# A change to a kernel

A Trainium2 kernel in Tile. Each change is traced through the code before it is run; then its result is given, and at the end why.

## The inputs

From the reference program:

~~~python
D_MODEL = 1024
BATCH = 1
SEQ = 512
DEPTH = 1
DEC_BATCH = 8
DEC_SEQ = 8
PAST_LEN = 4096
PAGE_SIZE = 128
CONV_W = 4
N_BRANCH = 3
EPS = 1e-6
RG_WIDTH = D_MODEL // 2
RG_BLOCKS = 8
RG_BLOCK = RG_WIDTH // RG_BLOCKS
RG_C = 8.0
S5_WIDTH = D_MODEL // 2
S5_GROUP = 16
S5_GROUPS = S5_WIDTH // S5_GROUP
S5_STATE = 64
GDN_HEADS = 4
GDN_DK = 128
GDN_DV = 128
GDN_QK = GDN_HEADS * GDN_DK
GDN_V = GDN_HEADS * GDN_DV
QKV_WIDTH = 2 * GDN_QK + GDN_V
GDN_CHUNK = 64
D_FF = ((8 * D_MODEL + 3 * 256 - 1) // (3 * 256)) * 256
N_IN = 2 * RG_WIDTH + S5_WIDTH + QKV_WIDTH + GDN_V + 2 * GDN_HEADS + N_BRANCH * D_MODEL
kernel_name = "hybrid_rglru_s5_gdn_decode_step"
_first_inputs = setup_inputs
_narrow_inputs = setup_inputs
~~~

## The kernel

This version passes the check below. Parts that the changes do not touch are left out, as marked.

~~~python
import math
from contextlib import ExitStack
import concourse.bass as bass
import concourse.tile as tile
from concourse import mybir
from concourse._compat import with_exitstack
F32 = mybir.dt.float32
F32R = mybir.dt.float32r
I32 = mybir.dt.int32
AF = mybir.ActivationFunctionType
OP = mybir.AluOpType
PSUM = bass.MemoryType.PSUM
DRAM = bass.MemoryType.DRAM
D = 1024
NT = 576
NP = 512
NB = 8
NTS = 8
NH = 288
# ... lines 20 to 22 left out
EPS = 1e-6
PADW = 3 + NP + NB * (3 + NTS)
CW = PADW - 3
SOFF = 3 + NP
# ... lines 27 to 32 stand in the diff
               ("rg_cw", 16), ("rg_cb", 4), ("rg_ba", 4), ("rg_bx", 4), ("rg_lam", 4), ("rg_h0", 32),
               ("glu_b", 4), ("gdn_cw", 48), ("nw", 1), ("a_log", 4), ("dt_b", 4),
               ("s5_d", 32), ("s5_are", 48), ("s5_aim", 48), ("s5_ldt", 48),
# ... lines 36 to 41 left out
for _k, _w in (("ident", 128), ("tri", 128), ("ones", 128), ("lvl", 7 * 128), ("tris", 64), ("bones", 64),
               ("bsel", 8), ("sgn", 2)):
    CON[_k] = (_n, _w)
    _n += _w
NCON = _n
IDX = {"rgx": 0, "rgg": 4, "u": 8, "q": 12, "k": 16, "v": 20, "z": 24, "gate": 28}
@with_exitstack
# ... lines 49 to 61 stand in the diff
        cnt[0] += 1
        return f"{s}_{cnt[0]}"
    def dump(name, ap):
        if dbg and name in dbg:
            SY.dma_start(dbg[name], ap)
# ... lines 67 to 69 left out
    def P(k):
        a, w = PAR[k]
        return par[:, a:a + w]
    def C(k):
        a, w = CON[k]
        return con[:, a:a + w]
    ident, tri, ones = C("ident"), C("tri"), C("ones")
    lvl = C("lvl").rearrange("p (l n) -> p l n", l=7)
    def small(sp, w, tag, dt=F32):
        return sp.tile([128, w], dt, name=nm(tag), tag=f"c_{tag}_{w}")
    def rsqrt_cols(sp, dst, src, n, pr, scale, eps, post=1.0):
# ... lines 81 to 85 left out
        V.tensor_scalar(v, src, scale, eps, op0=OP.mult, op1=OP.add)
        V.tensor_scalar(t, v.bitcast(I32), 1, None, op0=OP.logical_shift_right)
# ... lines 88 to 97 left out
        V.tensor_scalar(r, x, coefs[0], None, op0=OP.mult)
        for c in coefs[1:]:
            V.scalar_tensor_tensor(r, r, c, x, op0=OP.add, op1=OP.mult)
    def exp_cols(sp, dst, src, n, em1=None, alloc=None):
# ... lines 102 to 105 left out
        V.tensor_scalar(k, k, 12582912.0, None, op0=OP.subtract)
# ... lines 107 to 109 left out
        V.tensor_scalar(e.bitcast(I32), k, 127.0, 8388608.0, op0=OP.add, op1=OP.mult)
# ... lines 111 to 113 left out
        V.scalar_tensor_tensor(dst, r, 1.0, e, op0=OP.add, op1=OP.mult)
# ... lines 115 to 120 left out
        V.tensor_scalar(a, e, 2.0, None, op0=OP.add)
        V.reciprocal(a, a)
        V.tensor_tensor(z, e, a, op=OP.mult)
        V.tensor_tensor(a, z, z, op=OP.mult)
        horner(e, a, [1.0 / (2 * j + 1) for j in range(8, 0, -1)])
        V.scalar_tensor_tensor(z, e, 1.0, z, op0=OP.add, op1=OP.mult)
        V.tensor_scalar(a, src, 0.0, None, op0=OP.max)
        V.scalar_tensor_tensor(dst, z, 2.0, a, op0=OP.mult, op1=OP.add)
    KC = 4
    def wload(src, n):
        raw = wp.tile([128, n, 128], F32, name=nm("wr"), tag="wr", bufs=2)
        SY.dma_start(raw, src)
        out = []
        for a in range(0, n, KC):
# ... lines 135 to 142 stand in the diff
        n, k0 = len(x), 0
        for hi, lo, c in ws:
            for half in range(2):
                acc = ps[:, half, 0:NH]
                sl = slice(half * NH, half * NH + NH)
                for k in range(c):
                    xh, xl = x[k0 + k]
                    PE.matmul(acc, hi[:, k, :], xh[:, sl], start=k0 + k == 0, stop=False)
                    PE.matmul(acc, hi[:, k, :], xl[:, sl], start=False, stop=False)
                    PE.matmul(acc, lo[:, k, :], xh[:, sl], start=False, stop=k0 + k == n - 1)
            k0 += c
    def mmps(name="mm"):
        return psm.tile([128, 2, 512], F32, name=nm(name), tag="mm")
    def gemm(src, x, n=KT):
        w = wload(src, n)
        ps = mmps()
        mm3(ps, w, x)
        return ps
    def pv(ps):
        return ps[:, :, 0:NH]
    def tv(t):
        return t[:, 0:NT].rearrange("p (a n) -> p a n", a=2)
    def split(x, pool, tag, scale=None):
        if pool is None:
            hi, lo = T("brh", F32R)[:, :NT], T("brl", F32R)[:, :NT]
        else:
            hi = pool.tile([128, NT], F32R, name=nm(tag + "h"), tag=tag + "h")
            lo = pool.tile([128, NT], F32R, name=nm(tag + "l"), tag=tag + "l")
        if scale is None:
            S.activation(hi, x, AF.Copy)
            V.tensor_tensor(lo, x, hi.bitcast(F32), op=OP.subtract)
        else:
# ... lines 175 to 194 stand in the diff
            n *= d_
        v = t[:, 0:n]
        if len(dims) == 1:
            return v
        ax = "abcd"[:len(dims)]
        return v.rearrange("p (" + " ".join(ax) + ") -> p " + " ".join(ax),
                           **{a_: d_ for a_, d_ in zip(ax, dims)})
# ... lines 202 to 208 stand in the diff
    for k in range(KT):
        t = T("x")
        SY.dma_start(t[:, :NT], i["x"][:, k, :])
        xs.append(t)
        if k == 0:
            SY.dma_start(par, i["par"])
    ss = T("ss")
    for k in range(KT):
        if k == 0:
            S.activation(ss[:, :NT], xs[0][:, :NT], AF.Square)
        else:
            sq = T("sq")
            S.activation(sq[:, :NT], xs[k][:, :NT], AF.Square)
            V.tensor_tensor(ss[:, :NT], ss[:, :NT], sq[:, :NT], op=OP.add)
    rps = rows_of_rsqrt(cp, ss, 1.0 / D, EPS)
    h = []
    for k in range(KT):
        V.scalar_tensor_tensor(tv(xs[k]), tv(xs[k]), P("g_pre")[:, k:k + 1], pv(rps), op0=OP.mult, op1=OP.mult)
        h.append(split(xs[k][:, :NT], hp, "h"))
    def w_in(idx):
# ... lines 229 to 242 stand in the diff
    for n in range(5):
        w = 128 if n < 4 else 64
        PE.transpose(cps[:w, 8 * n:8 * n + 8], abr[0:8, 128 * n:128 * n + w], ident[0:8, 0:8])
    abc = cp.tile([128, 5, 8], F32, name="abcs")
# ... lines 247 to 251 left out
    V.tensor_scalar(beta, beta, 0.5, 0.5, op0=OP.mult, op1=OP.add)
# ... lines 253 to 264 left out
    for hd in range(4):
# ... lines 266 to 271 left out
    egl = cp.tile([128, 4, 4], F32, name="egl")
    S.activation(egl, cps[:, 32:48].rearrange("p (n c) -> p n c", c=4), AF.Exp)
    egls = cp.tile([128, 4, 8], F32, name="egls")
# ... lines 275 to 299 left out
        return y
    def two_part(t):
        return t[:, 0:NP], t[:, SOFF:SOFF + 11 * NB].rearrange("p (b t) -> p b t", t=11)[:, :, 0:NTS]
# ... lines 303 to 308 stand in the diff
        ps = w_in(IDX["u"] + m)
        u = T("u")
        uv = u[:, 0:NT].rearrange("p (j c) -> p j c", j=8)
# ... lines 312 to 318 stand in the diff
    NM = 4 * NS
    NE = NM + 80
    lt = {}
    for k in ("t1", "t2", "t3", "cr", "ci"):
        lt[k] = sp.tile([128, NS], F32, name="s5_" + k)
    are, aim = P("s5_are"), P("s5_aim")
    dts = sp.tile([128, NS], F32, name="s5_dt")
    exp_cols(sp, dts, P("s5_ldt"), NS)
    def S5T(name, *dims):
        return cut(sp5.tile([128, SW], F32, name=nm(name), tag="S"), dims)
# ... lines 329 to 334 left out
    exp_cols(sp, ee, ar, NM, em1=em, alloc=S5T)
    th = S5T("s5th", NE)
# ... lines 337 to 344 left out
    cs = S5T("s5cs", NE)
    V.tensor_scalar(nn, th, 2.0 / math.pi, 12582912.0, op0=OP.mult, op1=OP.add)
    V.tensor_scalar(nn, nn, 12582912.0, None, op0=OP.subtract)
# ... lines 348 to 352 left out
    V.tensor_tensor(x2, th, th, op=OP.mult)
    horner(sn, x2, [(-1.0) ** j / math.factorial(2 * j + 1) for j in range(5, 0, -1)])
    V.scalar_tensor_tensor(sn, sn, 1.0, th, op0=OP.add, op1=OP.mult)
    horner(cs, x2, [(-1.0) ** j / math.factorial(2 * j) for j in range(6, 0, -1)])
    V.tensor_scalar(th, nn, 0.25, 12582912.0, op0=OP.mult, op1=OP.add)
    V.tensor_scalar(th, th, 12582912.0, None, op0=OP.subtract)
    V.scalar_tensor_tensor(nn, th, -4.0, nn, op0=OP.mult, op1=OP.add)
    V.scalar_tensor_tensor(x2, nn, -1.0, nn, op0=OP.mult, op1=OP.min)
    V.scalar_tensor_tensor(nn, x2, 2.0, nn, op0=OP.add, op1=OP.mult)
    V.tensor_scalar(x2, x2, 1.0, None, op0=OP.add)
    t_ = S5T("s5t", NE)
    cm = S5T("s5cm", NE)
    V.tensor_tensor(t_, sn, nn, op=OP.mult)
    V.tensor_tensor(cm, cs, x2, op=OP.mult)
    V.tensor_tensor(cm, cm, t_, op=OP.subtract)
    V.scalar_tensor_tensor(cm, x2, -1.0, cm, op0=OP.add, op1=OP.add)
    V.tensor_tensor(t_, sn, x2, op=OP.mult)
    V.scalar_tensor_tensor(sn, cs, 1.0, nn, op0=OP.add, op1=OP.mult)
    V.tensor_tensor(sn, sn, t_, op=OP.add)
    V.tensor_scalar(cs, cm, 1.0, None, op0=OP.add)
# ... lines 373 to 376 left out
    V.tensor_tensor(dn, are, are, op=OP.mult)
    V.tensor_tensor(tq, aim, aim, op=OP.mult)
    V.tensor_tensor(dn, dn, tq, op=OP.add)
    V.reciprocal(dn, dn)
    V.tensor_tensor(lt["cr"], n1, are, op=OP.mult)
    V.tensor_tensor(tq, n2, aim, op=OP.mult)
    V.tensor_tensor(lt["cr"], lt["cr"], tq, op=OP.add)
    V.tensor_tensor(lt["cr"], lt["cr"], dn, op=OP.mult)
    V.tensor_tensor(n2, n2, are, op=OP.mult)
    V.tensor_tensor(n1, n1, aim, op=OP.mult)
    V.tensor_tensor(n2, n2, n1, op=OP.subtract)
# ... lines 388 to 391 left out
    for a in range(4):
        sl = slice(NS * a, NS * a + NS)
# ... lines 394 to 411 left out
    for a in range(6):
# ... lines 413 to 421 left out
        V.tensor_tensor(et[1][:, :, b:2 * b], e1, e2, op=OP.subtract)
    r8 = sp.tile([128, 16], F32, name="s5_r8")
    V.tensor_copy(r8, ee[:, NM - 16:NM])
    sgn = C("sgn")
# ... lines 426 to 445 stand in the diff
        V.tensor_tensor(bb[:, 0], bb[:, 0], t1, op=OP.add)
        V.tensor_tensor(t1, bc4[:, 0], col("ci"), op=OP.mult)
        V.tensor_tensor(bb[:, 1], bc4[:, 1], col("cr"), op=OP.mult)
        V.tensor_tensor(bb[:, 1], bb[:, 1], t1, op=OP.subtract)
        V.tensor_scalar(bc4[:, 2], bc4[:, 2], sgn[:, 1:2], None, op0=OP.mult)
        V.tensor_scalar(bc4[:, 3], bc4[:, 3], -1.0, None, op0=OP.mult)
        for a in range(2):
# ... lines 453 to 470 left out
            g_ = S5T("gm", 4, 128)
            gm.append(g_)
            tps = pss.tile([128, 4, 128], F32, name=nm("gtp"), tag="sm")
            for b_ in range(4):
                PE.transpose(tps[:, b_, :], bl[:, b_].rearrange("p d h -> p (d h)"), ident)
            S.activation(g_, tps, AF.Copy)
            kps = pss.tile([128, 4, 128], F32, name=nm("ktp"), tag="sm")
            for b_ in range(4):
                PE.matmul(kps[:, b_, :], brep[:, b_].rearrange("p d h -> p (d h)"),
# ... lines 480 to 486 stand in the diff
            xpv = xp[:, 0:288].rearrange("p (g c) -> p g c", c=72)
            for b_ in range(4):
                g = 2 * b_ + a
                PE.matmul(xpv[:, b_, :], gm[g // 4][:, g % 4, :], x[:, g, :], start=True, stop=True)
# ... lines 491 to 496 left out
        t1 = S5T("zt1", 4, 64)
        t2 = S5T("zt2", 4, 64)
        V.tensor_tensor(t1, er, Xr, op=OP.mult)
        V.tensor_tensor(t2, ei, Xi, op=OP.mult)
        V.tensor_tensor(z[:, 0], t1, t2, op=OP.subtract)
        t1 = S5T("zt1", 4, 64)
        t2 = S5T("zt2", 4, 64)
        V.tensor_tensor(t1, er, Xi, op=OP.mult)
        V.tensor_tensor(t2, ei, Xr, op=OP.mult)
        V.tensor_tensor(z[:, 1], t1, t2, op=OP.add)
        zs = S5T("zs", 2, 4, 64)
# ... lines 508 to 513 left out
        st = S5T("st", 8, 72)
        stv = st.rearrange("p (q e) c -> p e q c", e=2)
        G.memset(st[:, :, 0:1], 0.0)
        for ri in range(2):
            t1 = S5T("zt1", 4, 64)
# ... lines 519 to 522 left out
            for e in range(2):
                pr = slice(64 * e, 64 * e + 64)
# ... lines 525 to 528 left out
        for ri in range(2):
            t1 = sp.tile([128, 4, 8], F32, name=nm("ft1"), tag="ft1")
# ... lines 531 to 537 left out
        for a in range(2):
            yp = pss.tile([128, 512], F32, name=nm("s5yp"), tag="sm")
            ypv = yp[:, 0:288].rearrange("p (g c) -> p g c", c=72)
            for b_ in range(4):
                g = 4 * a + b_
                PE.matmul(ypv[:, b_, :], tm[:, g, :], x[:, g, :], start=True, stop=False)
                PE.matmul(ypv[:, b_, :], cl[g // 4][:, g % 4, 1:9, :].rearrange("p d h -> p (d h)"), st[:, g, :],
                          start=False, stop=True)
            V.tensor_tensor(y[:, 4 * a:4 * a + 4, :], y[:, 4 * a:4 * a + 4, :], ypv, op=OP.add)
        sq = S5T("s5sq", 8, 72)
# ... lines 548 to 554 stand in the diff
    softplus_cols(cp, spc, nl_, 4)
    rc = cp.tile([128, 4, 4], F32, name="rgc")
    V.tensor_scalar(rc[:, 0, :], spc, 2.0, None, op0=OP.mult)
    V.tensor_scalar(rc[:, 1, :], spc, -4.0, None, op0=OP.mult)
    V.tensor_scalar(rc[:, 2, :], P("rg_ba"), 0.5, None, op0=OP.mult)
    V.tensor_scalar(rc[:, 3, :], P("rg_bx"), 0.5, None, op0=OP.mult)
    hout = cp.tile([128, 4, 9], F32, name="hout")
    def gelu2(t, x, sq):
        S.activation(sq, x, AF.Square)
        V.tensor_scalar(sq, sq, 0.044715, 1.0, op0=OP.mult, op1=OP.add)
        V.tensor_tensor(sq, sq, x, op=OP.mult)
        S.activation(sq, sq, AF.Tanh, scale=math.sqrt(2.0 / math.pi))
        V.scalar_tensor_tensor(t, sq, 1.0, x, op0=OP.add, op1=OP.mult)
    def rg(m):
        ps = w_in(IDX["rgx"] + m)
# ... lines 570 to 593 stand in the diff
        V.tensor_scalar(a_, a_, -1.0, 1.0, op0=OP.mult, op1=OP.add)
        S.activation(th, th, AF.Sqrt)
        V.scalar_tensor_tensor(ti, ti, 1.0, xc[:, :NT], op0=OP.add, op1=OP.mult)
        V.scalar_tensor_tensor(th, a_, 1.0, th, op0=OP.add, op1=OP.mult)
        V.scalar_tensor_tensor(ti, ti, 0.5, th, op0=OP.mult, op1=OP.mult)
# ... lines 599 to 602 left out
        V.tensor_tensor(bv, bv, t8, op=OP.add)
        V.memset(av, 0.0)
        hh = T("rh")
        V.tensor_tensor_scan(hh[:, :NT], a_, ti, 0.0, op0=OP.mult, op1=OP.add)
        G.tensor_copy(hout[:, m, 0:1], hh[:, NP - 1:NP])
        G.tensor_copy(hout[:, m, 1:9], hh[:, NP:NT].rearrange("p (b t) -> p b t", t=NTS)[:, :, NTS - 1])
# ... lines 609 to 618 stand in the diff
            ps = w_in(IDX["gate"] + 8 * b + m)
            t = T("gt")
            S.activation(tv(t), pv(ps), AF.Tanh, scale=0.5)
            ps = mmps()
            mm3(ps, wload(i[name][m // 2][:, 4 * (m % 2):4 * (m % 2) + 4, :], 4), y)
            if not acc or len(acc) <= m:
                a = ap_.tile([128, NT], F32, name=nm("acc"), tag="acc")
                acc.append(a)
                dst = a
            else:
                dst = T("mt")
            if perm:
                for half in range(2):
                    f = lambda t_: t_[:, 0:NT].rearrange("p (c j) -> p j c", j=8)[:, 4 * half:4 * half + 4, :]
                    V.scalar_tensor_tensor(f(dst), f(t), 1.0, ps[:, half, 0:NH].rearrange("p (j c) -> p j c", j=4),
                                           op0=OP.add, op1=OP.mult)
            else:
# ... lines 636 to 659 stand in the diff
            pad = pad_in(ps, P("gdn_hist")[:, 24 * s:24 * s + 24], 4 + s)
            w = P("gdn_cw")[:, 4 * s:4 * s + 4]
            y = conv(pad, [w[:, a:a + 1] for a in range(4)], 0.0)
            t = T("sl")
            S.activation(t[:, :CW], y[:, :CW], AF.Tanh, scale=0.5)
            dst = kqe[:, 0, :] if nme == "k" else T(nme + "2")[:, :NT]
            tp_, ts_ = two_part(t)
            yp_, ys_ = two_part(y)
            V.scalar_tensor_tensor(dst[:, 0:NP], tp_, 1.0, yp_, op0=OP.add, op1=OP.mult)
            V.scalar_tensor_tensor(dst[:, NP:NT].rearrange("p (b t) -> p b t", t=NTS), ts_, 1.0, ys_,
                                   op0=OP.add, op1=OP.mult)
            out.append(dst)
# ... lines 672 to 699 stand in the diff
            return r
        kq = BB("kq", 2, NT)
        r = rows(cc[:, 0, :], ident)
# ... lines 703 to 719 stand in the diff
                            op0=OP.subtract, op1=OP.min)
        V.tensor_scalar(dts, rs[:64, 128:192], gc[:64, 4, hd:hd + 1], 0.0, op0=OP.subtract, op1=OP.min)
        S.activation(dt, dt, AF.Exp)
        S.activation(dts, dts, AF.Exp)
# ... lines 724 to 730 stand in the diff
                n = 2 * a + b
                sl = slice(128 * n, 128 * n + 128)
                PE.matmul(kp[:, b], k2[:, sl], kq[:, :, sl], start=True, stop=True)
            for b in range(2):
# ... lines 735 to 748 stand in the diff
                PE.transpose(tps[:, n, :], src[:, 128 * n:128 * n + 128], ident)
            V.tensor_tensor(dst[:, 0:4, :], tps, cl[:, 0:4, None].to_broadcast([128, 4, 128]), op=OP.mult)
        tps = pss.tile([128, 4, 128], F32, name=nm("tpss"), tag="sm")
# ... lines 752 to 774 stand in the diff
                    m = min(2, cnt_ - a)
                    pp = pss.tile([128, 2, 2, 128], F32, name=nm("pp"), tag="sm")
                    for b in range(m):
                        n = a + b
# ... lines 779 to 883 stand in the diff
    def post(psf, scale, eps, gname, alloc, emit):
        ss_, mx = None, []
        for m in range(8):
            ps = psf(m)
# ... lines 888 to 890 left out
            sq = T("sq")
# ... lines 892 to 896 left out
        rps = rows_of_rsqrt(tp, ss_, scale, eps)
# ... lines 898 to 912 left out
    ss = T("ss")
    for k in range(KT):
        if k == 0:
            S.activation(ss[:, :NT], x1[0], AF.Square)
        else:
            sq = T("sq")
            S.activation(sq[:, :NT], x1[k], AF.Square)
            V.tensor_tensor(ss[:, :NT], ss[:, :NT], sq[:, :NT], op=OP.add)
    rps = rows_of_rsqrt(tp, ss, 1.0 / D, EPS)
# ... lines 922 to 935 left out
        S.activation(tv(t), pv(pg), AF.Tanh, scale=0.5)
        V.scalar_tensor_tensor(tv(t), tv(t), 1.0, pv(pg), op0=OP.add, op1=OP.mult)
        V.tensor_tensor(tv(t), tv(t), pv(pu), op=OP.mult)
        act.append(split(t[:, :NT], fp, "f"))
    def down(m):
# ... lines 941 to 943 left out
        ps = mmps()
# ... lines 945 to 953 left out
def pack(inp):
# ... lines 955 to 957 left out
    cc = np.ascontiguousarray
# ... lines 959 to 975 left out
    wd = kt(g["ffn_w_down"][0])
    out["w_down"] = cc(wd)
    rw = np.zeros((4, 2, 128, 128), f)
# ... lines 979 to 1001 left out
    def lam(v):
        dup = np.tile(v.T, (2, 1))
        pr = v.reshape(16, 128).T
# ... lines 1005 to 1011 left out
    br, bi = (g[k][0].transpose(1, 0, 2) for k in ("s5_b_re", "s5_b_im"))
# ... lines 1013 to 1015 left out
    s0 = np.stack([g[k][0].reshape(8, 16, 128).transpose(2, 1, 0) for k in ("state_s5_re", "state_s5_im")], 1)
# ... lines 1017 to 1032 left out
    same = r[:, None] // 8 == r[None, :] // 8
# ... lines 1034 to 1042 left out
def unpack(r):
    import numpy as np
    cc = np.ascontiguousarray
# ... lines 1046 to 1050 left out
    s5 = r["s5"].transpose(1, 3, 2, 0).reshape(2, 9, 32, 64)
    gs = r["gdn_s"].transpose(2, 0, 1, 3)
    res = [y[:NP].reshape(1, NP, D), y[NP:].reshape(NB, NTS, D)]
    for sl in (slice(0, 1), slice(1, 9)):
        res += [a[sl][None] for a in (rgc, rgh, s5[0], s5[1], gdc, gs)]
    return tuple(cc(a) for a in res)
# ... lines 1057 to 1072 left out
~~~

## The check

Each version is built for the chip and then run in the instruction-level simulator with its race detector on. The run must end, and the outputs must be finite and agree with the reference within bounds. A version can fail by a data race, a semaphore race, a deadlock, NaN or inf, wrong values, a read of memory that it has not written, or a refusal by the build. The simulator fills memory that was never written with NaN and refuses most reads of bytes that still belong to an earlier tile. Tile gives a tile its slot at its first write; tiles of one tag take their slots in the order in which the code first writes them, while other ready work may be reordered; a deadlock over slots is found when the kernel is built.

## Change 1, to the kernel above

~~~diff
--- before.py
+++ after.py
@@ -27,6 +27,7 @@
 TW = 608
 BW = 1152
 SW = 576
+HIPRI = 20000
 PAR = {}
 _n = 0
 for _k, _w in (("g_pre", 8), ("g_post", 8), ("g_preff", 8), ("g_postff", 8),
@@ -49,13 +50,14 @@
 def hybrid_step(ctx: ExitStack, tc: tile.TileContext, i, o, dbg=None):
     nc = tc.nc
     V, S, G, PE, SY = nc.vector, nc.scalar, nc.gpsimd, nc.tensor, nc.sync
+    DQ = nc.sync
     const = ctx.enter_context(tc.tile_pool(name="const", bufs=1))
     wp = ctx.enter_context(tc.tile_pool(name="wp", bufs=4))
     hp = ctx.enter_context(tc.tile_pool(name="hp", bufs=8))
     ap_ = ctx.enter_context(tc.tile_pool(name="accp", bufs=8))
     tp = ctx.enter_context(tc.tile_pool(name="tp", bufs=1))
     psm = ctx.enter_context(tc.tile_pool(name="psm", bufs=2, space=PSUM))
-    pss = ctx.enter_context(tc.tile_pool(name="pss", bufs=4, space=PSUM))
+    pss = ctx.enter_context(tc.tile_pool(name="pss", bufs=3, space=PSUM))
     dr = ctx.enter_context(tc.tile_pool(name="dr", bufs=1, space=DRAM))
     cnt = [0]
     def nm(s):
@@ -135,8 +137,9 @@
             c = min(KC, n - a)
             hi = wp.tile([128, c, 128], F32R, name=nm("wh"), tag="wh")
             lo = wp.tile([128, c, 128], F32R, name=nm("wl"), tag="wl")
-            S.activation(hi, raw[:, a:a + c, :], AF.Copy)
-            V.tensor_tensor(lo, raw[:, a:a + c, :], hi.bitcast(F32), op=OP.subtract)
+            with tc.high_priority(offset=HIPRI):
+                S.activation(hi, raw[:, a:a + c, :], AF.Copy)
+                V.tensor_tensor(lo, raw[:, a:a + c, :], hi.bitcast(F32), op=OP.subtract)
             out.append((hi, lo, c))
         return out
     def mm3(ps, ws, x):
@@ -175,20 +178,28 @@
             S.activation(hi, x, AF.Copy, scale=scale)
             V.scalar_tensor_tensor(lo, x, scale, hi.bitcast(F32), op0=OP.mult, op1=OP.subtract)
         return hi, lo
-    def rows_of_rsqrt(sp, ss, scale, eps):
+    def rows_of_rsqrt(sp, ss, scale, eps, small_=False):
         cps = pss.tile([128, 512], F32, name=nm("cps"), tag="sm")
         for b in range(6):
             PE.matmul(cps[:96, b:b + 1], ss[:, 96 * b:96 * b + 96], ones[:, 0:1], start=True, stop=True)
         rc = small(sp, 6, "rs_o")
         rsqrt_cols(sp, rc[:96], cps[:96, 0:6], 6, 96, scale, eps)
-        rps = psm.tile([128, 2, 512], F32, name=nm("rows"), tag="mm")
+        if small_:
+            rps = [sr("rows"), sm("rows")]
+        else:
+            full = mmps("rows")
+            rps = [full[:, 0], full[:, 1]]
         for b in range(6):
             a, c = divmod(b, 3)
-            PE.matmul(rps[:, a, 96 * c:96 * c + 96], rc[:96, b:b + 1].to_broadcast([96, 128]), ident[:96, :96],
+            PE.matmul(rps[a][:, 96 * c:96 * c + 96], rc[:96, b:b + 1].to_broadcast([96, 128]), ident[:96, :96],
                       start=True, stop=True)
-        return rps
+        return rps if small_ else full
     def T(name, dt=F32):
         return tp_cur[0].tile([128, TW], dt, name=nm(name), tag="T")
+    def sr(name):
+        return pss.tile([128, 512], F32, name=nm(name), tag="sr", bufs=1)
+    def sm(name):
+        return pss.tile([128, 512], F32, name=nm(name), tag="sm")
     def cut(t, dims):
         n = 1
         for d_ in dims:
@@ -202,7 +213,7 @@
     def TT(name, *dims):
         return cut(T(name), dims)
     mix = ExitStack()
-    tp1 = mix.enter_context(tc.tile_pool(name="tp1", bufs=19))
+    tp1 = mix.enter_context(tc.tile_pool(name="tp1", bufs=17))
     cp = mix.enter_context(tc.tile_pool(name="cp", bufs=1))
     tp_cur = [tp1]
     xs = []
@@ -229,14 +240,17 @@
         return gemm(i["w_in"][idx], h)
     wab = cp.tile([128, 8, 8], F32, name="wab")
     SY.dma_start(wab, i["w_ab"])
-    abh = wp.tile([128, 8, 128], F32R, name="abh", tag="abh", bufs=1)
-    abl = wp.tile([128, 8, 128], F32R, name="abl", tag="abl", bufs=1)
-    G.memset(abh.bitcast(F32), 0.0)
-    G.memset(abl.bitcast(F32), 0.0)
-    V.tensor_copy(abh[:, :, 0:8], wab)
-    V.tensor_tensor(abl[:, :, 0:8], wab, abh[:, :, 0:8].bitcast(F32), op=OP.subtract)
-    ps = psm.tile([128, 2, 512], F32, name="abps", tag="mm")
-    mm3(ps, [(abh[:, 0:4], abl[:, 0:4], 4), (abh[:, 4:8], abl[:, 4:8], 4)], h)
+    wab_s = []
+    for a in range(0, 8, KC):
+        hi = wp.tile([128, KC, 128], F32R, name=nm("abh"), tag="wh")
+        lo = wp.tile([128, KC, 128], F32R, name=nm("abl"), tag="wl")
+        G.memset(hi.bitcast(F32), 0.0)
+        G.memset(lo.bitcast(F32), 0.0)
+        V.tensor_copy(hi[:, :, 0:8], wab[:, a:a + KC, :])
+        V.tensor_tensor(lo[:, :, 0:8], wab[:, a:a + KC, :], hi[:, :, 0:8].bitcast(F32), op=OP.subtract)
+        wab_s.append((hi, lo, KC))
+    ps = mmps("abps")
+    mm3(ps, wab_s, h)
     abr = T("abr")
     S.activation(tv(abr)[0:8], pv(ps)[0:8], AF.Copy)
     cps = pss.tile([128, 512], F32, name="abc", tag="sm")
@@ -303,6 +317,9 @@
     ph1 = ExitStack()
     sp = ph1.enter_context(tc.tile_pool(name="sp", bufs=1))
     sp5 = ph1.enter_context(tc.tile_pool(name="sp5", bufs=14))
+    rp = ph1.enter_context(tc.tile_pool(name="rp", bufs=3))
+    def R(name):
+        return rp.tile([128, NT], F32, name=nm(name), tag="R")
     us = dr.tile([512, 8, 72], F32, name="us")
     ys = dr.tile([512, 8, 72], F32, name="ys")
     def s5_u(m):
@@ -312,7 +329,7 @@
         for half in range(2):
             S.activation(uv[:, :, 36 * half:36 * half + 36], ps[:, half, 0:NH].rearrange("p (c j) -> p j c", j=8),
                          AF.Copy)
-        SY.dma_start(us[128 * m:128 * m + 128].rearrange("p j c -> p (j c)"), u[:, :NT])
+        DQ.dma_start(us[128 * m:128 * m + 128].rearrange("p j c -> p (j c)"), u[:, :NT])
     for m in range(4):
         s5_u(m)
     NS = 48
@@ -426,20 +443,20 @@
     s5o = sp.tile([128, 2, 16, 9], F32, name="s5o")
     def s5_group(m):
         g0 = 8 * m
-        s0p = sp.tile([128, 2, 4, 8], F32, name=nm("s0p"), tag="s0p")
-        SY.dma_start(s0p, i["s5_s0p"][m])
+        s0p = sp.tile([128, 2, 4, 8], F32, name=nm("s0p"), tag="s0p", bufs=2)
+        DQ.dma_start(s0p, i["s5_s0p"][m])
         x = S5T("s5x", 8, 72)
         for j in range(8):
-            SY.dma_start(x[16 * j:16 * j + 16], us[128 * m:128 * m + 128, j, :].rearrange("(g h) c -> h g c", h=16))
-        tm = sp.tile([128, 8, 128], F32, name=nm("tm"), tag="tm")
-        km = sp.tile([128, 8, 128], F32, name=nm("km"), tag="km")
+            DQ.dma_start(x[16 * j:16 * j + 16], us[128 * m:128 * m + 128, j, :].rearrange("(g h) c -> h g c", h=16))
+        tm = sp.tile([128, 8, 128], F32, name=nm("tm"), tag="tm", bufs=2)
+        km = sp.tile([128, 8, 128], F32, name=nm("km"), tag="km", bufs=2)
         G.memset(tm, 0.0)
         gm, cl = [], []
         bc4 = S5T("bc4", 4, 8, 16)
-        SY.dma_start(bc4, i["s5_bc"][m])
+        DQ.dma_start(bc4, i["s5_bc"][m])
         col = lambda k: lt[k][:, g0:g0 + 8, None].to_broadcast([128, 8, 16])
-        bb = sp.tile([128, 2, 8, 16], F32, name=nm("bb"), tag="bb")
-        t1 = sp.tile([128, 8, 16], F32, name=nm("bt1"), tag="bt1")
+        bb = sp.tile([128, 2, 8, 16], F32, name=nm("bb"), tag="bb", bufs=2)
+        t1 = sp.tile([128, 8, 16], F32, name=nm("bt1"), tag="bt1", bufs=2)
         V.tensor_scalar(bc4[:, 1], bc4[:, 1], sgn[:, 0:1], None, op0=OP.mult)
         V.tensor_tensor(t1, bc4[:, 0], col("cr"), op=OP.mult)
         V.tensor_tensor(bb[:, 0], bc4[:, 1], col("ci"), op=OP.mult)
@@ -480,7 +497,7 @@
                           c_[:, b_, 0:8, :].rearrange("p d h -> p (d h)"), start=True, stop=True)
             S.activation(km[:, e4, :], kps, AF.Copy)
         for j in range(8):
-            SY.dma_start(tm[16 * j:16 * j + 16, :, 16 * j:128], km[16 * j:16 * j + 16, :, 0:128 - 16 * j])
+            DQ.dma_start(tm[16 * j:16 * j + 16, :, 16 * j:128], km[16 * j:16 * j + 16, :, 0:128 - 16 * j])
         X = S5T("X", 2, 4, 72)
         for a in range(2):
             xp = pss.tile([128, 512], F32, name=nm("xp"), tag="sm")
@@ -548,7 +565,7 @@
         fl2 = lambda t_: t_.rearrange("p a c -> p (a c)")
         gelu2(fl2(y), fl2(y), fl2(sq))
         for j in range(8):
-            SY.dma_start(ys[128 * m:128 * m + 128, j, :].rearrange("(g h) c -> h g c", h=16), y[16 * j:16 * j + 16])
+            DQ.dma_start(ys[128 * m:128 * m + 128, j, :].rearrange("(g h) c -> h g c", h=16), y[16 * j:16 * j + 16])
     spc = cp.tile([128, 4], F32, name="spc")
     nl_ = cp.tile([128, 4], F32, name="nlam")
     V.tensor_scalar(nl_, P("rg_lam"), -1.0, None, op0=OP.mult)
@@ -570,24 +587,24 @@
         pad = pad_in(ps, P("rg_hist")[:, 24 * m:24 * m + 24], m)
         w = P("rg_cw")[:, 4 * m:4 * m + 4]
         y = conv(pad, [w[:, a:a + 1] for a in range(4)], P("rg_cb")[:, m:m + 1])
-        xc = T("xc")
+        xc = R("xc")
         yp_, ys_ = two_part(y)
         G.tensor_copy(xc[:, 0:NP], yp_)
         G.tensor_copy(xc[:, NP:NT].rearrange("p (b t) -> p b t", t=NTS), ys_)
         gts = []
         rgw = cp.tile([128, 2, 128], F32, name=nm("rgw"), tag="rgw", bufs=2)
-        SY.dma_start(rgw, i["rg_w"][:, 2 * m:2 * m + 2, :])
+        DQ.dma_start(rgw, i["rg_w"][:, 2 * m:2 * m + 2, :])
         for a in range(2):
-            gps = psm.tile([128, 2, 512], F32, name=nm("gps"), tag="mm")
+            t = R("rgt")
             for half in range(2):
-                PE.matmul(gps[:, half, 0:NH], rgw[:, a, :], xc[:, NH * half:NH * half + NH],
-                          start=True, stop=True)
-            t = T("rgt")
-            S.activation(tv(t), pv(gps), AF.Tanh, scale=0.5, bias=rc[:, 2 + a, m:m + 1])
+                hs = slice(NH * half, NH * half + NH)
+                gps = sr("gps")
+                PE.matmul(gps[:, 0:NH], rgw[:, a, :], xc[:, hs], start=True, stop=True)
+                S.activation(t[:, hs], gps[:, 0:NH], AF.Tanh, scale=0.5, bias=rc[:, 2 + a, m:m + 1])
             gts.append(t[:, :NT])
         tr, ti = gts
-        a_ = T("ra")[:, :NT]
-        th = T("rth")[:, :NT]
+        a_ = R("ra")[:, :NT]
+        th = R("rth")[:, :NT]
         S.activation(a_, tr, AF.Exp, scale=rc[:, 1, m:m + 1], bias=rc[:, 1, m:m + 1])
         S.activation(th, tr, AF.Tanh, scale=rc[:, 0, m:m + 1], bias=rc[:, 0, m:m + 1])
         V.scalar_tensor_tensor(a_, a_, 1.0, th, op0=OP.add, op1=OP.mult)
@@ -609,10 +626,10 @@
         ps = w_in(IDX["rgg"] + m)
         gx_ = T("rgx")
         S.activation(tv(gx_), pv(ps), AF.Copy)
-        sq = T("rsq")
+        sq = R("rsq")
         gelu2(gx_[:, :NT], gx_[:, :NT], sq[:, :NT])
         V.tensor_tensor(hh[:, :NT], hh[:, :NT], gx_[:, :NT], op=OP.mult)
-        return split(hh[:, :NT], None, "br")
+        return hh
     acc = []
     def merge(name, b, y, perm=False, ms=range(8)):
         for m in ms:
@@ -636,24 +653,47 @@
                 V.scalar_tensor_tensor(tv(dst), tv(t), 1.0, pv(ps), op0=OP.add, op1=OP.mult)
             if dst is not acc[m]:
                 G.tensor_tensor(acc[m], acc[m], dst[:, :NT], op=OP.add)
-    rg_y = []
+    hb = cp.tile([128, 4], F32, name="hb")
+    V.tensor_scalar(hb, P("glu_b"), 0.5, None, op0=OP.mult)
+    def s5_glu():
+        yl, yg = [], []
+        for m in range(4):
+            t = T("yg")
+            DQ.dma_start(t[:, :NT], ys[128 * m:128 * m + 128].rearrange("p j c -> p (j c)"))
+            yl.append(split(t[:, :NT], None, "br"))
+        for m in range(4):
+            ps = mmps()
+            mm3(ps, wload(i["glu_w"][m // 2][:, 4 * (m % 2):4 * (m % 2) + 4, :], 4), yl)
+            t = T("glt")
+            S.activation(tv(t), pv(ps), AF.Tanh, scale=0.25, bias=hb[:, m:m + 1])
+            y = T("yg")
+            yh, yo = yl[m]
+            G.tensor_tensor(y[:, :NT], yh.bitcast(F32), yo.bitcast(F32), op=OP.add)
+            V.scalar_tensor_tensor(y[:, :NT], t[:, :NT], 1.0, y[:, :NT], op0=OP.add, op1=OP.mult)
+            yg.append(y)
+        return [split(t[:, :NT], None, "br", scale=0.5) for t in yg]
+    rg_h = []
     for m in range(4):
         s5_group(m)
-        rg_y.append(rg(m))
-    SY.dma_start(o["s5"], s5o)
-    SY.dma_start(o["rg_h"], hout)
+        rg_h.append(rg(m))
+    DQ.dma_start(o["s5"], s5o)
+    DQ.dma_start(o["rg_h"], hout)
+    rg_y = [split(t[:, :NT], None, "br") for t in rg_h]
     merge("rg_wo", 0, rg_y)
     ph1.close()
     ph2 = ExitStack()
     gp = ph2.enter_context(tc.tile_pool(name="gp", bufs=1))
-    bp = ph2.enter_context(tc.tile_pool(name="bp", bufs=4))
+    bp = ph2.enter_context(tc.tile_pool(name="bp", bufs=2))
+    g5 = ph2.enter_context(tc.tile_pool(name="g5", bufs=5))
     def BB(name, *dims):
         return cut(bp.tile([128, BW], F32, name=nm(name), tag="B"), dims)
+    def GG(name, *dims):
+        return cut(g5.tile([128, NT], F32, name=nm(name), tag="G"), dims)
     def gdn_qkv(hd):
         out = []
-        kqe = gp.tile([128, 2, NT], F32, name=nm("kqe"), tag="kqe", bufs=2)
-        cols = gp.tile([128, 2, 5], F32, name=nm("rcol"), tag="rcol", bufs=2)
-        sqp = pss.tile([128, 512], F32, name=nm("sqp"), tag="sm")
+        kqe = gp.tile([128, 2, NT], F32, name=nm("kqe"), tag="kqe", bufs=3)
+        cols = gp.tile([128, 2, 5], F32, name=nm("rcol"), tag="rcol", bufs=3)
+        sqs = []
         for j, nme in enumerate(("q", "k", "v")):
             ps = w_in(IDX[nme] + hd)
             s = 4 * j + hd
@@ -672,28 +712,33 @@
             if j < 2:
                 sq = T("sq")
                 S.activation(sq[:, :NT], dst, AF.Square)
-                for n in range(5):
-                    wd = 128 if n < 4 else 64
-                    PE.matmul(sqp[:wd, 8 * j + n:8 * j + n + 1], sq[:, 128 * n:128 * n + wd], ones[:, 0:1],
-                              start=True, stop=True)
-        cs = gp.tile([128, 2, 5], F32, name=nm("csq"), tag="csq", bufs=2)
+                sqs.append(sq)
+        sqp = sm("sqp")
+        for j in range(2):
+            for n in range(5):
+                wd = 128 if n < 4 else 64
+                PE.matmul(sqp[:wd, 8 * j + n:8 * j + n + 1], sqs[j][:, 128 * n:128 * n + wd], ones[:, 0:1],
+                          start=True, stop=True)
+        cs = gp.tile([128, 2, 5], F32, name=nm("csq"), tag="csq", bufs=3)
         V.memset(cs[:, :, 4:5], 1.0)
         V.tensor_copy(cs[:, :, 0:4], sqp[:, 0:16].rearrange("p (j n) -> p j n", n=8)[:, :, 0:4])
         V.tensor_copy(cs[:64, :, 4:5], sqp[:64, 0:16].rearrange("p (j n) -> p j n", n=8)[:, :, 4:5])
         rsqrt_cols(gp, cols.rearrange("p a b -> p (a b)"), cs.rearrange("p a b -> p (a b)"), 10, 128, 1.0, 4 * EPS)
         V.tensor_scalar(cols[:, 0, :], cols[:, 0, :], 128.0 ** -0.5, None, op0=OP.mult)
         return out[0], kqe, out[2], cols
-    def gdn_prep(hd, q2, kqe, v2, cols):
+    def gdn_prep(hd, st_):
+        q2, kqe, v2, cols = gdn_qkv(hd)
+        yield
         k2 = kqe[:, 0, :]
         rq, rk = cols[:, 0, :], cols[:, 1, :]
         bt = beta[:, :, hd]
-        cc = gp.tile([128, 4, 5], F32, name=nm("cc"), tag="cc", bufs=2)
+        cc = gp.tile([128, 4, 5], F32, name=nm("cc"), tag="cc", bufs=3)
         V.tensor_tensor(cc[:, 0, :], bt, rk, op=OP.mult)
         V.scalar_tensor_tensor(cc[:, 1, :], egc[:, :, hd], -1.0, cc[:, 0, :], op0=OP.mult, op1=OP.mult)
         V.tensor_tensor(cc[:, 2, :], kdc[:, :, hd], rk, op=OP.mult)
         V.tensor_scalar(cc[:, 3, :], bt, 0.5, None, op0=OP.mult)
         def rows(src, rhs):
-            r = pss.tile([128, 512], F32, name=nm("rw"), tag="sm")
+            r = sm("rw")
             for n in range(4):
                 PE.matmul(r[:, 128 * n:128 * n + 128], src[:, n:n + 1].to_broadcast([128, 128]), rhs,
                           start=True, stop=True)
@@ -703,17 +748,17 @@
         V.tensor_tensor(kq[:, 0, 0:NP], k2[:, 0:NP], r, op=OP.mult)
         r = rows(rq, ident)
         V.tensor_tensor(kq[:, 1, 0:NP], q2[:, 0:NP], r, op=OP.mult)
-        rs = pss.tile([128, 512], F32, name=nm("rws"), tag="sm")
+        rs = sm("rws")
         for a, (src, rhs) in enumerate(((cc[:64, 0, 4:5], ident[:64, :64]), (rq[:64, 4:5], ident[:64, :64]),
                                         (gcl[:64, 4, hd:hd + 1], C("tris")[:64]))):
             PE.matmul(rs[:, 64 * a:64 * a + 64], src.to_broadcast([64, 128]), rhs, start=True, stop=True)
         V.tensor_tensor(kq[:, 0, NP:], k2[:, NP:], rs[:, 0:64], op=OP.mult)
         V.tensor_tensor(kq[:, 1, NP:], q2[:, NP:], rs[:, 64:128], op=OP.mult)
         gb = rows(gcl[:, 0:4, hd], tri)
-        eg = T("eg")
+        eg = GG("eg", NT)
         S.activation(eg[:, 0:NP], gb, AF.Exp)
         S.activation(eg[:, NP:NT], rs[:, 128:192], AF.Exp)
-        dt = TT("dt", 4, 128)
+        dt = GG("dt", 4, 128)
         dts = gp.tile([64, 64], F32, name=nm("dts"), tag="dts")
         for n in range(4):
             V.tensor_scalar(dt[:, n, :], gb[:, 128 * n:128 * n + 128], gc[:, n, hd:hd + 1], 0.0,
@@ -724,7 +769,8 @@
         G.tensor_tensor(dt, dt, tri[:, None, :].to_broadcast([128, 4, 128]), op=OP.mult)
         G.tensor_tensor(dts, dts, C("tris")[:64], op=OP.mult)
         V.tensor_tensor(kqe[:, 1, :], kq[:, 1, :], eg[:, :NT], op=OP.mult)
-        nq = gp.tile([128, 4, 2, 128], F32, name=nm("nq"), tag="nq", bufs=2)
+        yield
+        nq = gp.tile([128, 4, 2, 128], F32, name=nm("nq"), tag="nq", bufs=3)
         for a in range(2):
             kp = pss.tile([128, 2, 2, 128], F32, name=nm("kp"), tag="sm")
             for b in range(2):
@@ -735,14 +781,15 @@
                 n = 2 * a + b
                 V.scalar_tensor_tensor(nq[:, n], kp[:, b], rk[:, n:n + 1],
                                        dt[:, n, None, :].to_broadcast([128, 2, 128]), op0=OP.mult, op1=OP.mult)
-        nqs = gp.tile([64, 2, 64], F32, name=nm("nqs"), tag="nqs", bufs=2)
-        kp = pss.tile([128, 512], F32, name=nm("kps"), tag="sm")
+        nqs = gp.tile([64, 2, 64], F32, name=nm("nqs"), tag="nqs", bufs=3)
+        kp = sm("kps")
         kpv = kp[:64, 0:128].rearrange("p (a n) -> p a n", a=2)
         PE.matmul(kpv, k2[:, NP:NT], kq[:, :, NP:NT], start=True, stop=True)
         V.scalar_tensor_tensor(nqs, kpv, rk[:64, 4:5], dts[:, None, :].to_broadcast([64, 2, 64]),
                                op0=OP.mult, op1=OP.mult)
-        vb = gp.tile([128, 5, 128], F32, name=nm("vb"), tag="vb", bufs=2)
-        kd = gp.tile([128, 5, 128], F32, name=nm("kd"), tag="kd", bufs=2)
+        yield
+        vb = gp.tile([128, 5, 128], F32, name=nm("vb"), tag="vb", bufs=3)
+        kd = gp.tile([128, 5, 128], F32, name=nm("kd"), tag="kd", bufs=3)
         for dst, src, cl in ((vb, v2, cc[:, 3, :]), (kd, k2, cc[:, 2, :])):
             tps = pss.tile([128, 4, 128], F32, name=nm("tps"), tag="sm")
             for n in range(4):
@@ -752,23 +799,26 @@
         for a, (dst, src, cl) in enumerate(((vb, v2, cc[:, 3, :]), (kd, k2, cc[:, 2, :]))):
             PE.transpose(tps[:64, a, :], src[:, NP:NT], ident)
             V.tensor_scalar(dst[:64, 4, :], tps[:64, a, :], cl[:64, 4:5], None, op0=OP.mult)
+        st_.update(kqe=kqe, cc=cc, nq=nq, nqs=nqs, vb=vb, kd=kd)
+    def gdn_inv(st_):
         def invert(nmat, cnt_, w, levels, tagp):
-            tu = gp.tile([128, 4, 2, 128], F32, name=nm("tu"), tag="tu", bufs=2) if w == 128 else gp.tile([w, cnt_, 2, w], F32, name=nm("stu"), tag="stu", bufs=2)
+            tu = gp.tile([128, 4, 2, 128], F32, name=nm("tu"), tag="tu", bufs=1) if w == 128 else gp.tile([w, cnt_, 2, w], F32, name=nm("stu"), tag="stu", bufs=2)
             mk = lambda l: lvl[:w, l, None, :w].to_broadcast([w, cnt_, w])
-            nl = TT("nl", 4, 128) if w == 128 else gp.tile([w, cnt_, w], F32, name=nm("snl"), tag="snl", bufs=2)
+            nl = GG("nl", 4, 128) if w == 128 else gp.tile([w, cnt_, w], F32, name=nm("snl"), tag="snl", bufs=2)
             G.tensor_tensor(nl, nmat, mk(0), op=OP.mult)
             V.tensor_tensor(tu[:, :, 1, :], ident[:w, None, :w].to_broadcast([w, cnt_, w]), nl, op=OP.subtract)
             tps = pss.tile([128, 4, 128], F32, name=nm("tut"), tag="sm")
             for n in range(cnt_):
                 PE.transpose(tps[:w, n, :w], tu[:, n, 1, :], ident[:w, :w])
             S.activation(tu[:, :, 0, :], tps[:w, 0:cnt_, :w], AF.Copy)
+            yield
             for l in range(1, levels):
-                nl = TT("nl", 4, 128) if w == 128 else gp.tile([w, cnt_, w], F32, name=nm("snl"), tag="snl", bufs=2)
+                nl = GG("nl", 4, 128) if w == 128 else gp.tile([w, cnt_, w], F32, name=nm("snl"), tag="snl", bufs=2)
                 G.tensor_tensor(nl, nmat, mk(l), op=OP.mult)
                 yp = pss.tile([128, 4, 128], F32, name=nm("yp"), tag="sm")
                 for n in range(cnt_):
                     PE.matmul(yp[:w, n, :w], nl[:, n, :], tu[:, n, 0, :], start=True, stop=True)
-                y = TT("iy", 4, 128) if w == 128 else gp.tile([w, cnt_, w], F32, name=nm("sy"), tag="sy", bufs=2)
+                y = GG("iy", 4, 128) if w == 128 else gp.tile([w, cnt_, w], F32, name=nm("sy"), tag="sy", bufs=2)
                 S.activation(y, yp[:w, 0:cnt_, :w], AF.Copy)
                 last = l == levels - 1
                 for a in range(0, cnt_, 2):
@@ -779,105 +829,114 @@
                         if not last:
                             PE.matmul(pp[:w, b, 0, :w], tu[:, n, 1, :], y[:, n, :], start=True, stop=True)
                         PE.matmul(pp[:w, b, 1, :w], y[:, n, :], tu[:, n, 1, :], start=True, stop=True)
-                    f = 1 if last else 0
-                    V.tensor_tensor(tu[:, a:a + m, f:2, :], tu[:, a:a + m, f:2, :], pp[:w, 0:m, f:2, :w],
-                                    op=OP.subtract)
-            return tu
-        tu = invert(nq[:, :, 0, :], 4, 128, 7, "p")
-        tus = invert(nqs[:, None, 0, :], 1, 64, 3, "s")
-        return cc, nq, nqs, vb, kd, tu, tus
-    def gdn_run(hd, kqe, cc, nq, nqs, vb, kd, tu, tus):
+                    if last:
+                        V.tensor_tensor(nmat[:, a:a + m, :], tu[:, a:a + m, 1, :], pp[:w, 0:m, 1, :w],
+                                        op=OP.subtract)
+                    else:
+                        V.tensor_tensor(tu[:, a:a + m], tu[:, a:a + m], pp[:w, 0:m, :, :w], op=OP.subtract)
+                yield
+        yield from invert(st_["nq"][:, :, 0, :], 4, 128, 7, "p")
+        yield from invert(st_["nqs"][:, None, 0, :], 1, 64, 3, "s")
+    def gdn_run(hd, st_):
+        kqe, cc, nq, nqs, vb, kd = (st_[k] for k in ("kqe", "cc", "nq", "nqs", "vb", "kd"))
         so = BB("so", 9, 128)
-        s0 = BB("s0", 8, 128)
-        SY.dma_start(s0, i["gdn_s0"][hd])
+        s0 = so[:, 1:9, :]
+        DQ.dma_start(s0, i["gdn_s0"][hd])
         st = so[:, 0, :]
         oo = T("oo")
-        op_ = pss.tile([128, 4, 128], F32, name=nm("op"), tag="sm")
         for n in range(4):
             sl = slice(128 * n, 128 * n + 128)
+            w = sr("stp")
             if n:
-                zp = pss.tile([128, 512], F32, name=nm("zp"), tag="sm")
-                PE.matmul(zp[:, 0:128], kqe[:, 0, sl], st, start=True, stop=True)
+                PE.matmul(w[:, 0:128], kqe[:, 0, sl], st, start=True, stop=True)
                 r = gp.tile([128, 128], F32, name=nm("rr"), tag="rr", bufs=2)
-                V.scalar_tensor_tensor(r, zp[:, 0:128], cc[:, 1, n:n + 1], vb[:, n, :], op0=OP.mult, op1=OP.add)
+                V.scalar_tensor_tensor(r, w[:, 0:128], cc[:, 1, n:n + 1], vb[:, n, :], op0=OP.mult, op1=OP.add)
             else:
                 r = vb[:, 0, :]
-            vp = pss.tile([128, 512], F32, name=nm("vp"), tag="sm")
-            PE.matmul(vp[:, 0:128], tu[:, n, 1, :], r, start=True, stop=True)
+            PE.matmul(w[:, 128:256], nq[:, n, 0, :], r, start=True, stop=True)
             vn = gp.tile([128, 128], F32, name=nm("vn"), tag="vn", bufs=2)
-            S.activation(vn, vp[:, 0:128], AF.Copy)
+            S.activation(vn, w[:, 128:256], AF.Copy)
+            PE.matmul(w[:, 256:384], kd[:, n, :], vn, start=True, stop=True)
             if n:
-                PE.matmul(op_[:, n, :], st, kqe[:, 1, sl], start=True, stop=False)
-            PE.matmul(op_[:, n, :], vn, nq[:, n, 1, :], start=n == 0, stop=True)
-            PE.matmul(vp[:, 128:256], kd[:, n, :], vn, start=True, stop=True)
+                PE.matmul(w[:, 384:512], st, kqe[:, 1, sl], start=True, stop=False)
+            PE.matmul(w[:, 384:512], vn, nq[:, n, 1, :], start=n == 0, stop=True)
             if n:
-                V.scalar_tensor_tensor(st, st, egl[:, n, hd:hd + 1], vp[:, 128:256], op0=OP.mult, op1=OP.add)
+                V.scalar_tensor_tensor(st, st, egl[:, n, hd:hd + 1], w[:, 256:384], op0=OP.mult, op1=OP.add)
             else:
-                V.tensor_copy(st, vp[:, 128:256])
-        S.activation(oo[:, 0:NP], op_.rearrange("p a b -> p (a b)"), AF.Copy)
-        zq = pss.tile([128, 8, 2, 8], F32, name=nm("zq"), tag="sm")
+                V.tensor_copy(st, w[:, 256:384])
+            S.activation(oo[:, sl], w[:, 384:512], AF.Copy)
+            yield
+        zq = sr("zq")
+        zqv = zq[:, 0:128].rearrange("p (b a t) -> p b a t", b=8, a=2)
         for b in range(8):
             c0 = NP + 8 * b
-            PE.matmul(zq[:, b], s0[:, b, :], kqe[:, :, c0:c0 + 8], start=True, stop=True)
+            PE.matmul(zqv[:, b], s0[:, b, :], kqe[:, :, c0:c0 + 8], start=True, stop=True)
+        G.tensor_tensor(s0, s0, egls[:, hd, :, None].to_broadcast([128, 8, 128]), op=OP.mult)
         zt = gp.tile([128, 2, 8, 8], F32, name=nm("zt"), tag="zt")
-        S.activation(zt, zq.rearrange("p b a t -> p a b t"), AF.Copy)
-        zp = pss.tile([128, 512], F32, name=nm("zps"), tag="sm")
-        PE.transpose(zp[:64, 0:128], zt[:, 0].rearrange("p b t -> p (b t)"), ident)
+        S.activation(zt, zqv.rearrange("p b a t -> p a b t"), AF.Copy)
+        PE.transpose(zq[:64, 128:256], zt[:, 0].rearrange("p b t -> p (b t)"), ident)
         r = gp.tile([64, 128], F32, name=nm("rrs"), tag="rrs")
-        V.scalar_tensor_tensor(r, zp[:64, 0:128], cc[:64, 1, 4:5], vb[:64, 4, :], op0=OP.mult, op1=OP.add)
-        vp = pss.tile([128, 512], F32, name=nm("vps"), tag="sm")
-        PE.matmul(vp[:64, 0:128], tus[:, 0, 1, :], r, start=True, stop=True)
+        V.scalar_tensor_tensor(r, zq[:64, 128:256], cc[:64, 1, 4:5], vb[:64, 4, :], op0=OP.mult, op1=OP.add)
+        PE.matmul(zq[:64, 256:384], nqs[:, 0, :], r, start=True, stop=True)
         vn = gp.tile([64, 128], F32, name=nm("vns"), tag="vns")
-        S.activation(vn, vp[:64, 0:128], AF.Copy)
-        PE.matmul(vp[:, 128:192], vn, nqs[:, 1, :], start=True, stop=True)
-        V.tensor_tensor(oo[:, NP:NT], vp[:, 128:192], zt[:, 1].rearrange("p b t -> p (b t)"), op=OP.add)
-        vm = BB("vm", 8, 128)[:64]
-        G.tensor_tensor(vm, vn[:, None, :].to_broadcast([64, 8, 128]),
-                        C("bsel")[:64, :, None].to_broadcast([64, 8, 128]), op=OP.mult)
-        G.tensor_tensor(so[:, 1:9, :], s0, egls[:, hd, :, None].to_broadcast([128, 8, 128]), op=OP.mult)
+        S.activation(vn, zq[:64, 256:384], AF.Copy)
+        PE.matmul(zq[:, 384:448], vn, nqs[:, 1, :], start=True, stop=True)
+        V.tensor_tensor(oo[:, NP:NT], zq[:, 384:448], zt[:, 1].rearrange("p b t -> p (b t)"), op=OP.add)
+        yield
         for a in range(2):
-            up = pss.tile([128, 4, 128], F32, name=nm("up"), tag="sm")
-            PE.matmul(up, kd[:64, 4, :], vm[:, 4 * a:4 * a + 4, :], start=True, stop=True)
-            V.tensor_tensor(so[:, 1 + 4 * a:5 + 4 * a, :], so[:, 1 + 4 * a:5 + 4 * a, :], up, op=OP.add)
-        SY.dma_start(o["gdn_s"][hd], so)
-        return oo
+            vm = GG("vm", 4, 128)[:64]
+            G.tensor_tensor(vm, vn[:, None, :].to_broadcast([64, 4, 128]),
+                            C("bsel")[:64, 4 * a:4 * a + 4, None].to_broadcast([64, 4, 128]), op=OP.mult)
+            up = sr("up")
+            PE.matmul(up, kd[:64, 4, :], vm, start=True, stop=True)
+            V.tensor_tensor(so[:, 1 + 4 * a:5 + 4 * a, :], so[:, 1 + 4 * a:5 + 4 * a, :],
+                            up.rearrange("p (b d) -> p b d", b=4), op=OP.add)
+            yield
+        DQ.dma_start(o["gdn_s"][hd], so)
+        st_["oo"] = oo
     def gdn_out(hd, oo):
+        t = zs[hd]
+        sq = T("sq")
+        S.activation(sq[:, :NT], oo[:, :NT], AF.Square)
+        rps = rows_of_rsqrt(gp, sq, 1.0 / 128, EPS, small_=True)
+        for a in range(2):
+            hs = slice(NH * a, NH * a + NH)
+            V.scalar_tensor_tensor(oo[:, hs], oo[:, hs], P("nw"), rps[a][:, 0:NH], op0=OP.mult, op1=OP.mult)
+        V.tensor_tensor(oo[:, :NT], oo[:, :NT], t[:, :NT], op=OP.mult)
+        return split(oo[:, :NT], None, "br")
+    def z_gate(hd):
         ps = w_in(IDX["z"] + hd)
-        t = T("zt")
+        t = T("zs")
         S.activation(tv(t), pv(ps), AF.Tanh, scale=0.5)
         V.scalar_tensor_tensor(tv(t), tv(t), 1.0, pv(ps), op0=OP.add, op1=OP.mult)
-        sq = T("sq")
-        S.activation(sq[:, :NT], oo[:, :NT], AF.Square)
-        rps = rows_of_rsqrt(gp, sq, 1.0 / 128, EPS)
-        V.scalar_tensor_tensor(tv(oo), tv(oo), P("nw"), pv(rps), op0=OP.mult, op1=OP.mult)
-        V.tensor_tensor(oo[:, :NT], oo[:, :NT], t[:, :NT], op=OP.mult)
-        return split(oo[:, :NT], None, "br")
-    hb = cp.tile([128, 4], F32, name="hb")
-    V.tensor_scalar(hb, P("glu_b"), 0.5, None, op0=OP.mult)
-    def s5_glu():
-        yg, yl = [], []
-        for m in range(4):
-            t = T("yg")
-            SY.dma_start(t[:, :NT], ys[128 * m:128 * m + 128].rearrange("p j c -> p (j c)"))
-            yg.append(t)
-            yl.append(split(t[:, :NT], None, "br"))
-        for m in range(4):
-            ps = mmps()
-            mm3(ps, wload(i["glu_w"][m // 2][:, 4 * (m % 2):4 * (m % 2) + 4, :], 4), yl)
-            t = T("glt")
-            S.activation(tv(t), pv(ps), AF.Tanh, scale=0.25, bias=hb[:, m:m + 1])
-            V.scalar_tensor_tensor(yg[m][:, :NT], t[:, :NT], 1.0, yg[m][:, :NT], op0=OP.add, op1=OP.mult)
-        return [split(t[:, :NT], None, "br", scale=0.5) for t in yg]
-    oos = []
-    for hd in range(4):
-        q2, kqe, v2, cols = gdn_qkv(hd)
-        pr = gdn_prep(hd, q2, kqe, v2, cols)
-        oos.append(gdn_run(hd, kqe, *pr))
-        if hd == 0:
+        zs.append(t)
+    def weave(*gens):
+        gens = list(gens)
+        while gens:
+            for g_ in list(gens):
+                try:
+                    next(g_)
+                except StopIteration:
+                    gens.remove(g_)
+    zs, gdn_y = [], []
+    hs_ = [{} for _ in range(4)]
+    for step in range(6):
+        gens = []
+        if 0 <= step - 2:
+            gens.append(gdn_run(step - 2, hs_[step - 2]))
+        if 0 <= step - 1 < 4:
+            gens.append(gdn_inv(hs_[step - 1]))
+        if step < 4:
+            gens.append(gdn_prep(step, hs_[step]))
+        weave(*gens)
+        if step == 0:
             s5_y = s5_glu()
+        elif step < 3:
+            merge("s5_wo", 1, s5_y, perm=True, ms=range(4 * step - 4, 4 * step))
+        if step >= 2:
+            z_gate(step - 2)
+            gdn_y.append(gdn_out(step - 2, hs_[step - 2]["oo"]))
     SY.dma_start(o["cst"], cst)
-    merge("s5_wo", 1, s5_y, perm=True)
-    gdn_y = [gdn_out(hd, oos[hd]) for hd in range(4)]
     merge("gdn_wo", 2, gdn_y)
     ph2.close()
     mh = [split(acc[m], hp, "h") for m in range(8)]
~~~

### Trace

1. The hunks in order.
 - `HIPRI` constant.
 - `DQ = nc.sync` alias; `pss` goes from 4 to 3 bufs.
 - `wload` splits run under a priority offset.
 - `rows_of_rsqrt` gets `small_`; helpers `sr` (tag "sr", bufs=1) and `sm` (tag "sm"); `tp1` goes from 19 to 17.
 - The `w_ab` split moves to tags "wh"/"wl".
 - New pool `rp`, bufs=3, tag "R"; `R(name)` gives [128, 576] F32.
 - `s5_group`: bufs=2 on s0p, tm, km, bb, bt1.
 - `rg`: xc, rgt, ra, rth, rsq move from tag "T" to tag "R"; gps goes to "sr"; `rg` returns `hh`.
 - `s5_glu` moves and rebuilds y from hi+lo; the `rg_y` splits follow the loop.
 - `bp` goes from 4 to 2; new pool `g5`, bufs=5, tag "G"; kqe, cols, csq, cc, nq, nqs, vb, kd go to bufs=3.
 - The GDN functions become generators woven over 6 steps; `tu` goes to bufs=1; the inverse lands in `nmat`; `s0` aliases `so`; the stp, zq and up PSUM tiles use "sr".

2. PSUM space. `psm` holds 2 tiles of [128, 2, 512] F32, 4 KiB each, so 4 banks. `pss` holds 3 "sm" plus 1 "sr", 4 banks. That makes 8 of 8, which fits.

3. `rows_of_rsqrt`. With `small_=False`, `rps = [full[:, 0], full[:, 1]]` and `full` is returned, so the `pv(rps)` callers see the old shape. With `small_=True`, cps takes one sm, rows one sr and one sm; two of three sm slots are used. `sr` and `sm` are defined before the first call.

4. `w_ab`. Each of two trips writes one hi and one lo in "wh"/"wl", whose pool has bufs=4. The memset covers all 128 columns before the copy of columns 0:8, and `mm3` reads both pairs. At most 2 slots of each tag are live, and since the memset covers every column, nothing is read unwritten.

5. Tag "R" in `rg(0)`. How many R tiles are live at once, given 3 slots?
 - `xc = R("xc")`: first written by `G.tensor_copy(xc[:, 0:NP], yp_)`. Slot 1.
 - a=0: `t = R("rgt")`, first written by `S.activation(t[:, hs], gps[:, 0:NH], ...)`. Slot 2; this becomes `tr`.
 - a=1: a second "rgt". Slot 3; this becomes `ti`.
 - `a_ = R("ra")`: first written by `S.activation(a_, tr, AF.Exp, ...)`. This is a fourth tile, so one of the three has to be released first.

6. Can any of the three be released before that write?
 - `tr` is an operand of the very instruction that needs the slot, and `S.activation(th, tr, AF.Tanh, ...)` reads it again.
 - `xc` is read later by `V.scalar_tensor_tensor(ti, ti, 1.0, xc[:, :NT], op0=OP.add, op1=OP.mult)`.
 - `ti` is read and written by that same line and by `V.scalar_tensor_tensor(ti, ti, 0.5, th, ...)`. That second line needs `th`.
 `R` passes no bufs override, so the pool's `bufs=3` holds, and every call shares tag "R".

7. Could reordering free `xc` before `a_` is written? The only printed instruction standing between `xc` and its release is `ti = (ti + 1) * xc`. It depends on `ti` and `xc`, not on `a_` or `th`, so it could be scheduled early and release slot 1. Step 6 needs that correction. The next R tile is then `th`.

8. With `xc` released early, slots hold `tr`, `ti` and `a_`, and `th` is first written by `S.activation(th, tr, ...)`. `tr` is its operand and is held. `ti` waits for `ti * 0.5 * th`. `a_` is read by `V.scalar_tensor_tensor(a_, a_, 1.0, th, ...)`, which needs `th`. No slot can be released before `th` is written, and `th` cannot be written without one. So even the most generous order needs four R tiles (`tr`, `ti`, `a_`, `th`), and program order needs five with `xc`. The left-out lines cannot remove these reads, since all of them are printed. The cycle occurs in `rg(0)` on every schedule.

9. Tag "T" in phase two, 17 slots. At step 2, s5_y holds 8 and `oo` 1. During `gdn_qkv` for v, q2, two sq, y, sl and v2 make 6, for 15. The `conv` body is left out; one temporary would give 16. In `s5_glu`, 8 yl, 4 yg and one glt make 13. Both fit.

10. Tags "B" and "G". "B": one `so` and one `kq`, 2 of 2. `kq`'s last reads are in the nq/nqs piece, and `so` goes out by DMA before the next step's `so` is written. "G": dt lives across a yield; eg, nl, iy and vm each end inside a piece, so in code order at most 3 of 5.

11. bufs=3 tiles and `tu`. In step s, run(s-2), inv(s-1) and prep(s) hold exactly three heads. `tu` serves one inversion at a time. The last level writes `nmat[:, a:a + m, :]` after `nl` was taken from it, and run reads `nq[:, n, 0, :]`, the same matrix as the old `tu[:, n, 1, :]`.

12. "sr" bank in `gdn_run`. Does a start=True clear the accumulating group? The kd matmul into `w[:, 256:384]` precedes `st @ kqe` (start=True, stop=False), and only `vn @ nq` follows in that bank. The Trainium skill's "PSUM — Partial Sum Buffer" page says a `first_mm` clears written bits over the whole bank per quadrant. In code order none falls between the pair, and same-bank TensorE instructions keep queue order.

13. `s0 = so[:, 1:9, :]`: the zq matmuls read it before `G.tensor_tensor(s0, s0, ...)` scales it, a tracked write after read. `PE.matmul(up, kd[:64, 4, :], vm, ...)` pairs a [128, 512] output with a [64, 4, 128] operand, 512 columns each. Whether the builder wants equal dimensions is not shown, so the verdict does not rest on it.

14. SBUF growth in phase one: R adds 6912 bytes and the doubled s5 tiles about 9.7 KiB, while T gives back 4864 and abh/abl 8192. The net is near 4 KiB; the total cannot be formed from the printed lines.

15. Weighing. The R tag needs at least four live tiles with three slots in the first call of `rg`, on every schedule. The `up` shape and the SBUF total are only possible refusals. The forecast is a slot deadlock over tag "R", found when the kernel is built, at the first write of `ra` or `rth`.

Verdict before the run: it deadlocks (chance of passing: 3 in 100).

### Result

The version deadlocked.

~~~text
DeadlockException: Deadlock detected!
Tile rth_191_1162 (needed by I-1164, InstActivation from kernel.py::609) is waiting for a slot of tag 'R' of pool 'rp' (bufs=3); all of that tag's slots are held by ra_190_1161, rgt_184_1147, rgt_187_1154.
Tile rgw_405_2231 (needed by I-2232, InstDMACopy from kernel.py::596) is waiting for a slot of tag 'rgw' of pool 'cp' (bufs=2); all of that tag's slots are held by rgw_257_1507, rgw_331_1869.
Tile mm_273_1551 (needed by I-1552, InstMatmult from kernel.py::153) is waiting for a slot of tag 'mm' of pool 'psm' (bufs=2); all of that tag's slots are held by mm_199_1189, mm_253_1442.
Tile wh_343_1905 (needed by I-1907, InstActivation from kernel.py::141) is waiting for a slot of tag 'wh' of pool 'wp' (bufs=4); all of that tag's slots are held by wh_269_1543, wh_271_1547, wh_323_1796, wh_325_1800.
Tile wr_416_2265 (needed by I-2266, InstDMACopy from kernel.py::134) is waiting for a slot of tag 'wr' of pool 'wp' (bufs=2); all of that tag's slots are held by wr_342_1903, wr_396_2156.
Tile csq_1010_5882 (needed by I-5883, InstMemset from kernel.py::723) is waiting for a slot of tag 'csq' of pool 'gp' (bufs=3); all of that tag's slots are held by csq_562_3362, csq_667_3905, csq_821_4807.
If the tiles on a line above must be live at the same time, raise bufs= for their tag or give some of them another tag.
  line 1128, in kernel: with _tile.TileContext(nc) as tc:
~~~

## Trying a fix

Step 8 of the trace found this fault: `rth_191_1162` waits for a slot of tag 'R' while `ra_190_1161` and the two `rgt` tiles, `rgt_184_1147` and `rgt_187_1154`, hold all three. A repair must place `th` elsewhere; tag "T" already exists and costs no further SBUF.

~~~diff
--- before.py
+++ after.py
@@ -605,5 +605,5 @@
         tr, ti = gts
         a_ = R("ra")[:, :NT]
-        th = R("rth")[:, :NT]
+        th = T("rth")[:, :NT]
         S.activation(a_, tr, AF.Exp, scale=rc[:, 1, m:m + 1], bias=rc[:, 1, m:m + 1])
         S.activation(th, tr, AF.Tanh, scale=rc[:, 0, m:m + 1], bias=rc[:, 0, m:m + 1])
~~~

R then needs `tr`, `ti` and one slot passed from `xc` to `ra`, which the message shows happening. `th` can be written, and `tr`, `ra` and `ti` drain before later R tiles. T holds at most four `rh` tiles and a few temporaries in `rg`, below 17, although `conv` is left out. No SBUF is added. The later waits look like consequences, but the GDN rework may hide a second fault. Chance of passing: 77 in 100.

The patched version passed the check.

The run confirms that moving `rth` to tag "T" clears the deadlock and that no second fault hid behind it; the patched version was not run on a chip. The patch cures the fault for the check and gives up only `rth`'s place on "R". "A repair must place `th` elsewhere" is too strong: `bufs=4` on `rp` would give `th` a slot, for 2304 more bytes per partition, untested.

## Why change 1 failed

The rule, which the message itself states, is that tiles which must be live together need that many `bufs` or another tag. Before the change `xc`, both `rgt` tiles, `ra` and `rth` drew on tag "T", whose pool `tp1` had `bufs=19`, so `th` had a slot beside the tiles that wait for it.

The other waits of the message were likely queues backed up behind this one: the patch touches none of those tags and the build then succeeds.

On a chip. The build stops while the instructions are being ordered, so no program exists and nothing reaches a chip.

The trace in hindsight. The forecast was right, and by the real cause. Step 8 decided it, and the holders it names are exactly those in the message. Step 7 rightly corrected step 6 about `xc`.

Step 4's "At most 2 slots of each tag are live" is too broad: two is the count of the `w_ab` pairs alone. "wh" has four slots shared with `wload`, and the message later shows all four held. Step 11's "exactly three heads" holds for steps 2 and 3 only. Steps 1 and 4 work on two heads and steps 0 and 5 on one, so three is the most.

Step 14 recounts correctly: 6912 + 9984 - 4864 - 8192 = 3840 bytes. Step 9 rested partly on the left-out `conv` body, and step 14 had no total. The patched version keeps the `up` matmul and the pools, so its pass settles the doubts over `up`'s shape and over space.

To carry over. When temporaries move to a new small tag, list at each first write the tiles of that tag that still have a later reader or writer, counting the writing instruction's own operands. If every slot is held by a tile that has at least one remaining reader which needs the new tile, no reordering frees one.
